# A change to a kernel

A Trainium2 kernel in Tile. Each change is traced through the code before it is run; then its result is given, and at the end why.

## The inputs

From the reference program:

~~~python
D_MODEL = 2048
BATCH = 1
SEQ = 256
DEPTH = 2
N_MIXERS = 2
N_ATTN_LAYERS = (DEPTH + N_MIXERS - 1) // N_MIXERS
N_RNN_LAYERS = DEPTH // N_MIXERS
GRID_W = 64
ROPE_THETA = 10000.0
HEAD_DIM = 128
N_Q_HEADS = D_MODEL // HEAD_DIM
N_KV_HEADS = 4
GQA_GROUP = N_Q_HEADS // N_KV_HEADS
Q_BLOCK = 128
ROPE_AXIS_DIM = HEAD_DIM // 2
ROPE_FREQS = ROPE_AXIS_DIM // 2
QKV_DIM = (N_Q_HEADS + 2 * N_KV_HEADS) * HEAD_DIM
D_RNN = D_MODEL
RNN_BLOCK_W = 256
RNN_BLOCKS = D_RNN // RNN_BLOCK_W
CONV_W = 4
CONV_LEFT = 2
CONV_RIGHT = CONV_W - 1 - CONV_LEFT
LRU_C = 8.0
D_FF = -(-8 * D_MODEL // (3 * 256)) * 256
EPS = 1e-6
kernel_name = "hybrid_axial_gqa_rglru_encoder"
_drawn_inputs = setup_inputs
def setup_inputs(seed: int = 0) -> dict:
    key = jax.random.key(seed)
    ks = jax.random.split(key, 24)
    f32 = jnp.float32
    def nrm(k, shape, fan_in):
        return jax.random.normal(k, shape, f32) * (fan_in ** -0.5)
    def small(k, shape, scale=0.01):
        return jax.random.normal(k, shape, f32) * scale
    u = jax.random.uniform(ks[15], (N_RNN_LAYERS, 2, D_RNN), f32, minval=0.9, maxval=0.999)
    s_lam = u ** (1.0 / LRU_C)
    rnn_lambda = jnp.log(s_lam) - jnp.log1p(-s_lam)
    return {
        "x": jax.random.normal(ks[0], (BATCH, SEQ, D_MODEL), f32),
        "norm_mix": 1.0 + small(ks[1], (DEPTH, D_MODEL), 0.02),
        "norm_ffn": 1.0 + small(ks[2], (DEPTH, D_MODEL), 0.02),
        "attn_w_qkv": nrm(ks[3], (N_ATTN_LAYERS, D_MODEL, QKV_DIM), D_MODEL),
        "attn_q_gain": 1.0 + small(ks[4], (N_ATTN_LAYERS, HEAD_DIM), 0.02),
        "attn_k_gain": 1.0 + small(ks[5], (N_ATTN_LAYERS, HEAD_DIM), 0.02),
        "attn_w_o": nrm(ks[6], (N_ATTN_LAYERS, N_Q_HEADS * HEAD_DIM, D_MODEL), N_Q_HEADS * HEAD_DIM),
        "rnn_w_in": nrm(ks[7], (N_RNN_LAYERS, D_MODEL, 2 * D_RNN), D_MODEL),
        "rnn_conv_w": nrm(ks[8], (N_RNN_LAYERS, CONV_W, D_RNN), CONV_W),
        "rnn_conv_b": small(ks[9], (N_RNN_LAYERS, D_RNN)),
        "rnn_w_a": nrm(ks[10], (N_RNN_LAYERS, 2, RNN_BLOCKS, RNN_BLOCK_W, RNN_BLOCK_W), RNN_BLOCK_W),
        "rnn_b_a": small(ks[11], (N_RNN_LAYERS, 2, D_RNN)),
        "rnn_w_i": nrm(ks[12], (N_RNN_LAYERS, 2, RNN_BLOCKS, RNN_BLOCK_W, RNN_BLOCK_W), RNN_BLOCK_W),
        "rnn_b_i": small(ks[13], (N_RNN_LAYERS, 2, D_RNN)),
        "rnn_lambda": rnn_lambda,
        "rnn_w_out": nrm(ks[14], (N_RNN_LAYERS, D_RNN, D_MODEL), D_RNN),
        "ffn_w_gate": nrm(ks[16], (DEPTH, D_MODEL, D_FF), D_MODEL),
        "ffn_w_up": nrm(ks[17], (DEPTH, D_MODEL, D_FF), D_MODEL),
        "ffn_w_down": nrm(ks[18], (DEPTH, D_FF, D_MODEL), D_FF),
    }
def setup_inputs(seed=0):
    import zlib
    import numpy as np
    out = dict(_drawn_inputs(seed))
    spreads = {}
    factors = {'norm_mix': 3.765,
     'norm_ffn': 2.669,
     'attn_q_gain': 8.0,
     'attn_k_gain': 8.0,
     'rnn_b_a': 44.938,
     'rnn_b_i': 32.626,
     'rnn_conv_b': 3.228}
    for name, (base, spread) in spreads.items():
        noise = np.random.default_rng([zlib.crc32(name.encode()), seed]).standard_normal(out[name].shape)
        drawn = base * np.exp(spread * noise) if base else spread * noise
        out[name] = __import__('jax').numpy.asarray(drawn.astype(out[name].dtype))
    for name, factor in factors.items():
        out[name] = (out[name] * factor).astype(out[name].dtype)
    return out
~~~

## The kernel

This version passes the check below.

~~~python
from contextlib import ExitStack
from functools import partial
import numpy as np
import concourse.bacc as bacc
import concourse.bass as bass
import concourse.tile as tile
from concourse import mybir
from concourse._compat import with_exitstack
from concourse.bass_utils import run_bass_kernel_spmd
F32 = mybir.dt.float32
F32R = mybir.dt.float32r
AF = mybir.ActivationFunctionType
ALU = mybir.AluOpType
AX = mybir.AxisListType
P = 128
S = 256
D = 2048
KT = D // P
NQ = 16
NKV = 4
GROUP = NQ // NKV
NBLK = 8
DFF = 5632
PARTS = [16, 14, 14]
HALF = 8
COMMON = {"ss", "sq", "nv", "nr", "rsq_t", "fg", "fu"}
EPS = 1e-6
LRU_C = 8.0
GRID_W = 64
GELU_C = 0.7978845608028654
WHEN = (20, 23, 24, 36, 39, 42, 46, 50, 54, 66, 67, 69, 71, 73)
WHEN_LAST = (11, 13, 14, 22, 24, 27, 28, 29, 30, 33, 34, 35, 36, 37)
PK = {}
_o = 0
for _n, _w in (
    ("norm_mix", 32), ("norm_ffn", 32), ("conv_w", 64), ("conv_b", 16),
    ("b_a", 32), ("b_i", 32), ("lam", 32), ("gains", 4),
):
    PK[_n] = _o
    _o += _w
PKW = _o
@with_exitstack
def trunk(ctx, tc, w, out):
    nc = tc.nc
    act, dve, pool, pe, sync = nc.scalar, nc.vector, nc.gpsimd, nc.tensor, nc.sync
    cst = ctx.enter_context(tc.tile_pool(name="cst", bufs=1))
    wp = ctx.enter_context(tc.tile_pool(name="wp", bufs=3))
    xp = ctx.enter_context(tc.tile_pool(name="xp", bufs=16))
    tp = ctx.enter_context(tc.tile_pool(name="tp", bufs=2))
    scope = [tp]
    ps_a = ctx.enter_context(tc.tile_pool(name="ps_a", bufs=4, space=bass.MemoryType.PSUM))
    ps_m = ctx.enter_context(tc.tile_pool(name="ps_m", bufs=4, space=bass.MemoryType.PSUM))
    uid = [0]
    def nm(s):
        uid[0] += 1
        return f"{s}_{uid[0]}"
    def tmp(tag, shape=(P, S), dt=F32, bufs=2):
        pl = tp if tag in COMMON else scope[-1]
        return pl.tile(list(shape), dt, tag=tag, name=nm(tag), bufs=bufs)
    def load_w(src, kt, pieces=1):
        parts = []
        for a in range(0, kt, HALF):
            n = min(HALF, kt - a)
            raw = wp.tile([P, HALF, P], F32, tag="raw", name=nm("raw"), bufs=6)
            hi = wp.tile([P, HALF, P], F32R, tag="hi", name=nm("hi"), bufs=5)
            lo = wp.tile([P, HALF, P], F32R, tag="lo", name=nm("lo"), bufs=5)
            for i in range(0, n, n // pieces):
                sl = slice(i, i + n // pieces)
                if pieces > 1:
                    k = (a + i) // 4
                    sync.dma_start(out=xq[k], in_=w["x"][:, 4 * k : 4 * k + 4, :])
                sync.dma_start(out=raw[:, sl, :], in_=src[:, a + i : a + sl.stop, :])
                act.copy(hi[:, sl, :], raw[:, sl, :])
                dve.tensor_tensor(lo[:, sl, :], raw[:, sl, :], hi[:, sl, :].bitcast(F32), ALU.subtract)
            parts += [(hi[:, i, :], lo[:, i, :]) for i in range(n)]
        return parts
    order = [(w["w_qkv"][h % 24], KT) for h in range(NQ, NQ + 24)]
    order += [(w["w_o"][j], KT) for j in range(KT)]
    def ffn_order(l):
        at = np.cumsum([0] + PARTS)
        units = [[(w[f"w_{m}{l}"][i], KT) for m in ("gate", "up")] for i in range(at[-1])]
        seq = units[: at[1]]
        for p, n in enumerate(PARTS):
            more = units[at[p + 1] : at[p + 2]] if p + 1 < len(PARTS) else []
            seq += more[:1] + [[(w[f"w_down{l}_{p}"][j], n) for j in range(KT)]] + more[1:]
        return sum(seq, [])
    order += ffn_order(0)
    for b in range(-1, NBLK):
        xin = range(2 * b + 2, 2 * b + 4) if b + 1 < NBLK else []
        yin = range(KT + 2 * b, KT + 2 * b + 2) if b >= 0 else []
        order += [(w["w_in"][c], KT) for c in (*xin, *yin)]
    order += [(w["w_out"][j], KT) for j in range(KT)]
    order += ffn_order(1)
    loaded = []
    taken = [0]
    def chunk(ahead=1):
        n = taken[0]
        taken[0] += 1
        while len(loaded) < min(n + 1 + ahead, len(order)):
            loaded.append(load_w(*order[len(loaded)], pieces=1 if loaded else 2))
        got, loaded[n] = loaded[n], None
        return got
    clock = [0]
    waiting = []
    def later(delay, fn):
        waiting.append((clock[0] + delay, fn))
    def step():
        clock[0] += 1
        due = [i for i, (t, _) in enumerate(waiting) if t <= clock[0]]
        if due:
            waiting.pop(due[0])[1]()
    def flush():
        while waiting:
            waiting.pop(0)[1]()
    def new_acc():
        return ps_a.tile([P, 2 * S], F32, tag="acc", name=nm("acc"))
    def blocks(acc, wt, xs, k0, k1):
        for k in range(k0, k1):
            hi, lo = wt[k]
            pe.matmul(acc, hi, xs[k], start=(k == 0), stop=False)
            pe.matmul(acc[:, S:], lo, xs[k][:, :S], start=False, stop=(k == len(wt) - 1))
            step()
    def project(wt, xs):
        acc = new_acc()
        blocks(acc, wt, xs, 0, len(wt))
        return acc
    def project_sum(wt, xs):
        acc = new_acc()[:, :S]
        for k, (hi, lo) in enumerate(wt):
            pe.matmul(acc, hi, xs[k][:, :S], start=(k == 0), stop=False)
            pe.matmul(acc, hi, xs[k][:, S:], start=False, stop=False)
            pe.matmul(acc, lo, xs[k][:, :S], start=False, stop=(k == len(wt) - 1))
            step()
        return acc
    def evac(acc, tag):
        t = tmp(tag)
        act.copy(t, acc[:, S:])
        dve.tensor_tensor(t, acc[:, :S], t, ALU.add)
        return t
    def split(dst, src):
        dve.tensor_copy(dst[:, :S], src)
        dve.tensor_tensor(dst[:, S:], src, dst[:, :S].bitcast(F32), ALU.subtract)
    xq = [cst.tile([P, 4, S], F32, tag=f"x{k}", name=f"x{k}") for k in range(KT // 4)]
    x_sb = [xq[k // 4][:, k % 4, :] for k in range(KT)]
    pk = cst.tile([P, PKW], F32, tag="pk", name="pk")
    at = ctx.enter_context(ExitStack())
    ap = at.enter_context(tc.tile_pool(name="ap", bufs=2))
    scope.append(ap)
    cn = ap.tile([P, 2 * S + 2 * P], F32, tag="cn", name="cn", bufs=1)
    ones = cst.tile([P, P], F32, tag="ones", name="ones")
    eps_t = cst.tile([P, 1], F32, tag="eps", name="eps_t")
    act.dma_start(out=pk, in_=w["pk"])
    pool.memset(ones, 1.0)
    pool.memset(eps_t, EPS)
    rope_c, rope_s = cn[:, :S], cn[:, S : 2 * S]
    ident, perm = cn[:, 2 * S : 2 * S + P], cn[:, 2 * S + P :]
    def col(name, i):
        o = PK[name] + i
        return pk[:, o : o + 1]
    class Norm:
        def __init__(self, gname, gofs):
            self.g = (gname, gofs)
            self.xs = []
            self.ss = tmp("ss", bufs=1)
        def add(self, k):
            self.scale(k)
            self.square(k, pool)
        def scale(self, k):
            g = col(self.g[0], self.g[1] + k)
            t = xp.tile([P, 2 * S], F32R, tag="xg", name=nm("xg"), bufs=16)
            act.activation(t[:, :S], x_sb[k], AF.Copy, scale=g)
            dve.scalar_tensor_tensor(t[:, S:], x_sb[k], g, t[:, :S].bitcast(F32), ALU.mult, ALU.subtract)
            self.xs.append(t)
        def square(self, k, eng):
            sq = self.ss if k == 0 else tmp("sq", bufs=4)
            if eng is act:
                act.activation(sq, x_sb[k], AF.Square)
            else:
                eng.tensor_tensor(sq, x_sb[k], x_sb[k], ALU.mult)
            if k:
                pool.tensor_tensor(self.ss, self.ss, sq, ALU.add)
        def finish_later(self):
            later(10, self.finish)
        def finish(self):
            pst = ps_m.tile([P, 2 * S], F32, tag="pm", name=nm("pm"))
            pe.matmul(pst[:, :S], ones, self.ss, start=True, stop=True)
            self.v = tmp("nv", bufs=1)
            dve.tensor_scalar(self.v, pst[:, :S], 1.0 / D, EPS, ALU.mult, ALU.add)
            self.r = rsqrt(self.v, "nr")
    def rsqrt(v, tag):
        r = tmp(tag)
        t = tmp("rsq_t")
        table_act(t, v, AF.Ln)
        table_act(r, t, AF.Exp, scale=-0.5)
        dve.tensor_tensor(t, v, r, ALU.mult)
        dve.scalar_tensor_tensor(t, t, -0.5, r, ALU.mult, ALU.mult)
        dve.scalar_tensor_tensor(r, t, 1.5, r, ALU.add, ALU.mult)
        return r
    def add_residual(j, acc, norm):
        dve.tensor_tensor(x_sb[j], x_sb[j], acc[:, :S], ALU.add)
        dve.tensor_tensor(x_sb[j], x_sb[j], acc[:, S:], ALU.add)
        if norm is not None:
            norm.add(j)
    prev = [None]
    def table_op(i):
        if prev[0] is not None:
            tc.add_manual_dep(
                i.ins, prev[0].ins.name,
                mybir.DependencyInfo(mybir.DependencyClass.NoSync, mybir.DependencyReason.DATA),
                reason="activation tables",
            )
        prev[0] = i
    def table_act(*a, **k):
        table_op(act.activation(*a, **k))
    def ln_exp_tables():
        table_op(act.preload_act_table_set("natural_log_exp_and_others"))
    ln_exp_tables()
    n0 = Norm("norm_mix", 0)
    first = chunk(0)
    for k in range(KT):
        n0.scale(k)
    for k in range(KT):
        n0.square(k, act if k % 2 else pool)
    act.dma_start(out=cn, in_=w["cn"])
    eb = ap.tile([P, S], F32, tag="eb", name="eb", bufs=1)
    def first_rms():
        n0.finish()
        dve.tensor_scalar(eb, n0.v, EPS, None, ALU.mult)
    acc0 = project(first, n0.xs)
    later(20, first_rms)
    rope = []
    for i, sc in ((0, float(P) ** -0.5), (2, 1.0)):
        c = ap.tile([P, S], F32, tag=f"rc{i}", name=f"rc{i}", bufs=1)
        s = ap.tile([P, S], F32, tag=f"rs{i}", name=f"rs{i}", bufs=1)
        dve.tensor_scalar(c, rope_c, col("gains", i), sc, ALU.mult, ALU.mult)
        dve.tensor_scalar(s, rope_s, col("gains", i + 1), sc, ALU.mult, ALU.mult)
        rope.append((c, s))
    def head_norm_rope(acc, tabs, dst, then=None, delay=6):
        c, s = tabs
        y = evac(acc, "hy")
        sq = tmp("hsq")
        act.activation(sq, y, AF.Square)
        a = tmp("ha")
        pool.tensor_tensor(a, y, c, ALU.mult)
        def stage():
            pst = ps_m.tile([P, 2 * S], F32, tag="pm", name=nm("pm"))
            pe.matmul(pst[:, :S], ones, sq, start=True, stop=True)
            pe.matmul(pst[:, S:], perm, y, start=True, stop=True)
            v = tmp("hv")
            dve.scalar_tensor_tensor(v, pst[:, :S], 1.0 / P, eb, ALU.mult, ALU.add)
            f = rsqrt(v, "hf")
            b = tmp("hb")
            dve.tensor_tensor(b, pst[:, S:], s, ALU.mult)
            pool.tensor_tensor(a, a, b, ALU.add)
            dve.tensor_tensor(dst, a, f, ALU.mult)
            if then:
                later(14, then)
        later(delay, stage)
    kT = [ap.tile([P, S], F32, tag=f"kT{h}", name=f"kT{h}", bufs=1) for h in range(NKV)]
    vt = [ap.tile([P, 2, P], F32, tag=f"vt{h}", name=f"vt{h}", bufs=1) for h in range(NKV)]
    for h in range(NKV):
        acc = project(chunk(), n0.xs) if h else acc0
        head_norm_rope(acc, rope[1], kT[h], delay=10 if h else 24)
    lam = pk[:, PK["lam"] : PK["lam"] + 32]
    cs = cst.tile([P, 32], F32, tag="cs", name="cs")
    ncs = cst.tile([P, 32], F32, tag="ncs", name="ncs")
    e, s, s2, q = (tmp(f"lr{i}", (P, 32), bufs=1) for i in range(4))
    dve.tensor_scalar(s, lam, -1.0, None, ALU.mult)
    dve.tensor_tensor(e, lam, s, ALU.max)
    table_act(e, e, AF.Exp, scale=-1.0)
    dve.tensor_scalar(s2, e, 2.0, None, ALU.add)
    dve.reciprocal(s2, s2)
    dve.tensor_tensor(e, e, s2, ALU.mult)
    dve.tensor_tensor(s2, e, e, ALU.mult)
    dve.tensor_scalar(q, s2, 2.0 / 15.0, 2.0 / 13.0, ALU.mult, ALU.add)
    for d in (11, 9, 7, 5, 3, 1):
        dve.tensor_tensor(q, q, s2, ALU.mult)
        dve.tensor_scalar(q, q, 2.0 / d, None, ALU.add)
    dve.tensor_tensor(q, q, e, ALU.mult)
    dve.scalar_tensor_tensor(q, s, 0.0, q, ALU.max, ALU.add)
    dve.tensor_scalar(cs, q, LRU_C, None, ALU.mult)
    dve.tensor_scalar(ncs, q, -LRU_C, None, ALU.mult)
    def value(h, acc):
        t = evac(acc, "hy")
        dve.tensor_tensor(t, t, n0.r, ALU.mult)
        def stage():
            pst = ps_m.tile([P, 2 * S], F32, tag="pm", name=nm("pm"))
            for a in range(2):
                pe.transpose(pst[:, a * P : (a + 1) * P], t[:, a * P : (a + 1) * P], ident)
            act.copy(vt[h][:].rearrange("p a d -> p (a d)"), pst[:, :S])
        later(9, stage)
    for h in range(NKV):
        value(h, project(chunk(), n0.xs))
    def attend(h, acc, dst):
        q = tmp("hq")
        g = h // GROUP
        def scores():
            sc = ps_m.tile([P, 2, S], F32, tag="pm", name=nm("pm"))
            for a in range(2):
                pe.matmul(sc[:, a, :], q[:, a * P : (a + 1) * P], kT[g], start=True, stop=True)
            mx = tmp("mx", (P, 2))
            dve.tensor_reduce(mx, sc, AX.X, ALU.max, negate=True)
            pr = tmp("pr", (P, 2, S))
            sm = tmp("sm", (P, 2))
            for a in range(2):
                table_act(pr[:, a, :], sc[:, a, :], AF.Exp, bias=mx[:, a : a + 1], accum_out=sm[:, a : a + 1])
            rs = tmp("rs", (P, 2))
            dve.reciprocal(rs, sm)
            for a in range(2):
                dve.tensor_scalar(pr[:, a, :], pr[:, a, :], rs[:, a : a + 1], None, ALU.mult)
            def turn():
                pt = ps_m.tile([P, 2, S], F32, tag="pm", name=nm("pm"))
                for b in range(2):
                    for a in range(2):
                        pe.transpose(pt[:, b, a * P : (a + 1) * P], pr[:, a, b * P : (b + 1) * P], ident)
                pT = tmp("pT", (P, 2, S))
                act.copy(pT, pt)
                def values():
                    po = ps_m.tile([P, 2 * S], F32, tag="pm", name=nm("pm"))
                    for b in range(2):
                        pe.matmul(po[:, :S], vt[g][:, b, :], pT[:, b, :], start=(b == 0), stop=(b == 1))
                    split(dst, po[:, :S])
                later(6, values)
            later(11, turn)
        head_norm_rope(acc, rope[0], q, scores)
    def act_tile():
        return xp.tile([P, 2 * S], F32R, tag="act", name=nm("act"), bufs=18)
    o_t = [act_tile() for _ in range(NQ)]
    for h in range(NQ):
        attend(h, project(chunk(h < NQ - 1), n0.xs), o_t[h])
    nf = Norm("norm_ffn", 0)
    head = [(new_acc(), chunk(1 - j)) for j in range(2)]
    for acc, wt in head:
        blocks(acc, wt, o_t, 0, 12)
    flush()
    at.close()
    scope.pop()
    for j in range(KT):
        if j < 2:
            acc, wt = head[j]
            blocks(acc, wt, o_t, 12, KT)
        else:
            acc = project(chunk(), o_t)
        add_residual(j, acc, nf)
    nf.finish_later()
    def ffn(l, norm, nxt):
        def unit(i, last=False):
            g = evac(project(chunk(), norm.xs), "fg")
            dve.tensor_tensor(g, g, norm.r, ALU.mult)
            table_act(g, g, AF.Silu)
            pool.tensor_tensor(g, g, norm.r, ALU.mult)
            if last:
                u = tmp("fu")
                dve.tensor_tensor(u, project_sum(chunk(), norm.xs), g, ALU.mult)
            else:
                u = evac(project(chunk(), norm.xs), "fu")
                dve.tensor_tensor(u, u, g, ALU.mult)
            h = act_tile()
            split(h, u)
            return h
        bounds = np.cumsum([0] + PARTS)
        hid = [unit(i) for i in range(PARTS[0])]
        for p, n in enumerate(PARTS):
            last = p == len(PARTS) - 1
            cur = hid
            hid = [] if last else [unit(bounds[p + 1])]
            for j in range(KT):
                if last and j == KT - 1:
                    dve.tensor_tensor(x_sb[j], x_sb[j], project_sum(chunk(), cur), ALU.add)
                    if nxt is not None:
                        nxt.add(j)
                else:
                    add_residual(j, project(chunk(), cur), nxt if last else None)
                if last and nxt is None:
                    sync.dma_start(out=out[:, j, :], in_=x_sb[j])
            if not last:
                hid += [unit(i, i == DFF // P - 1) for i in range(bounds[p + 1] + 1, bounds[p + 2])]
        if nxt is not None:
            nxt.finish_later()
    nr = Norm("norm_mix", KT)
    ffn(0, nf, nr)
    rt = ctx.enter_context(ExitStack())
    scope.append(rt.enter_context(tc.tile_pool(name="rp", bufs=2)))
    def conv_branch(ct):
        acc = project_sum(chunk(), nr.xs)
        b = tmp("cb", (P, S + 4))
        pool.memset(b[:, 0:2], 0.0)
        pool.memset(b[:, S + 2 : S + 4], 0.0)
        dve.tensor_tensor(b[:, 2 : S + 2], acc, nr.r, ALU.mult)
        xc = tmp("xc", bufs=4)
        act.activation(xc, b[:, 0:S], AF.Identity, bias=col("conv_b", ct), scale=col("conv_w", ct))
        for k in range(1, 4):
            dve.scalar_tensor_tensor(xc, b[:, k : k + S], col("conv_w", KT * k + ct), xc, ALU.mult, ALU.add)
        xs = tmp("xs", (P, 2 * S), F32R, bufs=4)
        split(xs, xc)
        return xc, xs
    def gelu_branch(ct):
        acc = project_sum(chunk(), nr.xs)
        y = tmp("fg")
        dve.tensor_tensor(y, acc, nr.r, ALU.mult)
        t = tmp("fu")
        pool.tensor_tensor(t, y, y, ALU.mult)
        pool.tensor_scalar(t, t, 0.044715, 1.0, ALU.mult, ALU.add)
        pool.tensor_tensor(t, t, y, ALU.mult)
        return y, t
    def load_gates(b, i):
        raw = tmp("graw", (P, HALF, P), bufs=1)
        hi = tmp("ghi", (P, HALF, P), F32R, bufs=1)
        lo = tmp("glo", (P, HALF, P), F32R, bufs=1)
        sync.dma_start(out=raw, in_=w["w_gates"][b, :, HALF * i : HALF * i + HALF, :])
        act.copy(hi, raw)
        pool.tensor_tensor(lo, raw, hi[:].bitcast(F32), ALU.subtract)
        return hi, lo
    class Block:
        def __init__(self, b):
            self.b = b
            self.gw = {}
            self.xcs, self.ys, self.gls = [], [], []
            self.gate, self.th, self.hs = {}, {}, {}
        def load(self, i):
            self.gw[i] = load_gates(self.b, i)
        def gelu(self):
            for y, t in self.ys:
                table_act(t, t, AF.Tanh, scale=GELU_C)
                gl = tmp("gl")
                pool.tensor_scalar(t, t, 0.5, 0.5, ALU.mult, ALU.add)
                pool.tensor_tensor(gl, y, t, ALU.mult)
                self.gls.append(gl)
        def gates(self, g):
            b = self.b
            hi, lo = self.gw[g // 2]
            pst = ps_m.tile([P, 2 * S], F32, tag="pm", name=nm("pm"))
            for j in range(2):
                o = pst[:, j * S : (j + 1) * S]
                for k in range(2):
                    m = 4 * (g % 2) + 2 * k + j
                    x = self.xcs[k][1]
                    pe.matmul(o, hi[:, m, :], x[:, :S], start=(k == 0), stop=False)
                    pe.matmul(o, hi[:, m, :], x[:, S:], start=False, stop=False)
                    pe.matmul(o, lo[:, m, :], x[:, :S], start=False, stop=(k == 1))
            for j in range(2):
                bias = col("b_a" if g < 2 else "b_i", (g % 2) * KT + 2 * b + j)
                sg = tmp(f"sg{g}")
                table_act(sg, pst[:, j * S : (j + 1) * S], AF.Sigmoid, bias=bias)
                if g >= 2:
                    pool.tensor_tensor(sg, sg, self.xcs[j][0], ALU.mult)
                else:
                    self.th[g, j] = tmp("th", bufs=4)
                    c = g * KT + 2 * b + j
                    table_act(self.th[g, j], sg, AF.Tanh, scale=cs[:, c : c + 1])
                self.gate[g, j] = sg
        def decay(self, d, j):
            a, th, c = self.gate[d, j], self.th[d, j], d * KT + 2 * self.b + j
            table_act(a, a, AF.Exp, scale=ncs[:, c : c + 1])
            q = tmp("aq")
            pool.tensor_tensor(q, a, a, ALU.mult)
            dve.scalar_tensor_tensor(th, q, 1.0, th, ALU.add, ALU.mult)
        def scan(self, d, j):
            a, th = self.gate[d, j], self.th[d, j]
            table_act(th, th, AF.Sqrt)
            dve.tensor_tensor(th, th, self.gate[2 + d, j], ALU.mult)
            h = tmp("h")
            if d == 0:
                dve.tensor_tensor_scan(h, a, th, 0.0, ALU.mult, ALU.add)
            else:
                dve.tensor_tensor_scan(h[:, ::-1], a[:, ::-1], th[:, ::-1], 0.0, ALU.mult, ALU.add)
            self.hs[d] = h
            if d == 1:
                h = self.hs[0]
                pool.tensor_tensor(h, h, self.hs[1], ALU.add)
                pool.tensor_tensor(h, h, self.gls[j], ALU.mult)
                split(g_t[2 * self.b + j], h)
    g_t = [act_tile() for _ in range(KT)]
    units = [(d, j) for j in range(2) for d in range(2)]
    blk = nxt = None
    for b in range(-1, NBLK):
        blk, nxt = nxt, Block(b + 1) if b + 1 < NBLK else None
        if blk:
            when = WHEN if nxt else WHEN_LAST
            work = [partial(blk.gates, 0), partial(blk.gates, 1), partial(blk.load, 1)]
            work += [partial(blk.gates, 2), partial(blk.gates, 3)]
            work += [partial(blk.decay, *u) for u in units]
            work += [blk.gelu]
            work += [partial(blk.scan, *u) for u in units]
            for t, fn in zip(when, work):
                later(t, fn)
        if nxt:
            nxt.xcs = [conv_branch(2 * b + 2 + i) for i in range(2)]
            later(WHEN[4] - 2 * KT if blk else 0, partial(nxt.load, 0))
        if blk:
            blk.ys = [gelu_branch(2 * b + i) for i in range(2)]
    nf = Norm("norm_ffn", KT)
    head = [(new_acc(), chunk(1 - j)) for j in range(2)]
    for acc, wt in head:
        blocks(acc, wt, g_t, 0, KT - 2)
    flush()
    rt.close()
    scope.pop()
    for j in range(KT):
        if j < 2:
            acc, wt = head[j]
            blocks(acc, wt, g_t, KT - 2, KT)
        else:
            acc = project(chunk(), g_t)
        add_residual(j, acc, nf)
    nf.finish_later()
    ffn(1, nf, None)
def _tiles(a):
    k, n = a.shape
    return np.ascontiguousarray(a.reshape(k // P, P, n // P, P).transpose(2, 1, 0, 3))
def _feat(a):
    return a.reshape(-1, P).T
def _consts():
    f = np.float32
    nf = P // 4
    freqs = f(10000.0) ** (-np.arange(nf, dtype=f) / f(nf))
    p = np.arange(P)
    t = np.arange(S)
    axis, half, fr = p // 64, (p % 64) // 32, freqs[p % 32]
    pos = np.where(axis[:, None] == 0, (t // GRID_W)[None, :], (t % GRID_W)[None, :]).astype(f)
    ang = pos * fr[:, None]
    sgn = np.where(half == 0, f(-1.0), f(1.0))[:, None]
    eye = np.eye(P, dtype=f)
    return np.ascontiguousarray(np.concatenate([np.cos(ang), np.sin(ang) * sgn, eye, eye[p ^ 32]], 1).astype(f))
def kernel(**inp):
    inp = {k: np.asarray(v) for k, v in inp.items()}
    swap = np.arange(P) ^ 32
    gq, gk = inp["attn_q_gain"][0], inp["attn_k_gain"][0]
    pk = np.concatenate(
        [
            _feat(inp["norm_mix"]), _feat(inp["norm_ffn"]), _feat(inp["rnn_conv_w"][0]),
            _feat(inp["rnn_conv_b"][0]), _feat(inp["rnn_b_a"][0]), _feat(inp["rnn_b_i"][0]),
            _feat(inp["rnn_lambda"][0]), np.stack([gq, gq[swap], gk, gk[swap]], 1),
        ],
        1,
    )
    arr = {
        "x": np.ascontiguousarray(inp["x"][0].reshape(S, KT, P).transpose(2, 1, 0)),
        "pk": np.ascontiguousarray(pk),
        "cn": _consts(),
        "w_qkv": _tiles(inp["attn_w_qkv"][0]),
        "w_o": _tiles(inp["attn_w_o"][0]),
        "w_in": _tiles(inp["rnn_w_in"][0]),
        "w_out": _tiles(inp["rnn_w_out"][0]),
    }
    gates = np.concatenate([inp["rnn_w_a"][0], inp["rnn_w_i"][0]], 0)
    gates = gates.reshape(4, NBLK, 2, P, 2, P).transpose(1, 3, 0, 2, 4, 5)
    arr["w_gates"] = np.ascontiguousarray(gates).reshape(NBLK, P, 16, P)
    for l in range(2):
        arr[f"w_gate{l}"] = _tiles(inp["ffn_w_gate"][l])
        arr[f"w_up{l}"] = _tiles(inp["ffn_w_up"][l])
        r0 = 0
        for p, n in enumerate(PARTS):
            arr[f"w_down{l}_{p}"] = _tiles(inp["ffn_w_down"][l][r0 * P : (r0 + n) * P])
            r0 += n
    nc = bacc.Bacc("TRN2", target_bir_lowering=False, num_devices=1)
    w = {n: nc.dram_tensor(f"in_{n}_dram", a.shape, F32, kind="ExternalInput").ap() for n, a in arr.items()}
    out = nc.dram_tensor("out_0_dram", (P, KT, S), F32, kind="ExternalOutput").ap()
    with tile.TileContext(nc, schedule_with_timeline_sim=True) as tc:
        with tc.manual_schedule(engines={mybir.EngineType.PE}):
            trunk(tc, w, out)
    r = run_bass_kernel_spmd(nc, [{f"in_{n}_dram": a for n, a in arr.items()}], core_ids=[0])
    got = np.asarray(r.results[0]["out_0_dram"])
    return np.ascontiguousarray(got.transpose(2, 1, 0)).reshape(1, S, D)
~~~

## The check

Each version is built for the chip and then run in the instruction-level simulator with its race detector on. The run must end, and the outputs must be finite and agree with the reference within bounds. A version can fail by a data race, a semaphore race, a deadlock, NaN or inf, wrong values, a read of memory that it has not written, or a refusal by the build. The simulator fills memory that was never written with NaN and refuses most reads of bytes that still belong to an earlier tile. Tile gives a tile its slot at its first write; tiles of one tag take their slots in the order in which the code first writes them, while other ready work may be reordered; a deadlock over slots is found when the kernel is built. The race detector takes semaphore waits and drains, with what follows from them, as order. Queue order serves between TensorE's matmuls and transposes, except in the row-tile case below; on another engine it does not order a compute instruction's write after an earlier compute instruction's read, whatever the distance. It also counts as data races, when nothing orders them, two engines on one PSUM bank and 32-partition quadrant, reads included; two matmuls from different row tiles of one tiling mode into one bank and quadrant; and two Pool instructions in which different Q7 cores both read or both write the same 16 partitions, the cores being counted from each operand's start partition. A wait on an engine's compute instruction covers its earlier compute instructions. Most reads of SBUF or PSUM bytes last written under another tensor's name are refused, padding included.

## Change 1, to the kernel above

~~~diff
--- before.py
+++ after.py
@@ -28,6 +28,7 @@
 LRU_C = 8.0
 GRID_W = 64
 GELU_C = 0.7978845608028654
+GB = 2
 WHEN = (20, 23, 24, 36, 39, 42, 46, 50, 54, 66, 67, 69, 71, 73)
 WHEN_LAST = (11, 13, 14, 22, 24, 27, 28, 29, 30, 33, 34, 35, 36, 37)
 PK = {}
@@ -405,8 +406,8 @@
         return y, t
     def load_gates(b, i):
         raw = tmp("graw", (P, HALF, P), bufs=1)
-        hi = tmp("ghi", (P, HALF, P), F32R, bufs=1)
-        lo = tmp("glo", (P, HALF, P), F32R, bufs=1)
+        hi = tmp("ghi", (P, HALF, P), F32R, bufs=GB)
+        lo = tmp("glo", (P, HALF, P), F32R, bufs=GB)
         sync.dma_start(out=raw, in_=w["w_gates"][b, :, HALF * i : HALF * i + HALF, :])
         act.copy(hi, raw)
         pool.tensor_tensor(lo, raw, hi[:].bitcast(F32), ALU.subtract)
~~~

### Trace

1. The diff in order.
 - Hunk 1 adds the constant `GB = 2`; no buffer by itself.
 - Hunk 2 changes `bufs=1` to `bufs=GB` for tags `ghi` and `glo` in `load_gates`. Both are `(P, HALF, P)` in F32R, in the pool at `scope[-1]`. `graw`, the DMA, the two converting instructions and every index stay.

2. Name check. `GB` is defined at module level before `trunk` is called, and no other `GB` occurs; `GRID_W` and `GELU_C` are distinct. `tmp` passes `bufs` straight to `pl.tile`. This closes.

3. Which pool pays? `ghi` and `glo` are not in `COMMON`, so `tmp` takes `scope[-1]`. `load_gates` runs only from `Block.load`, queued by `later` in the recurrent phase and run by `step` or `flush` before `rt.close()`. The pool is therefore `rp`.

4. Does the second slot alter data order? First trip: block 0 has `later(0, partial(nxt.load, 0))`, which writes `graw`, `ghi`, `glo` slot 0. In the next round `load(1)` at delay 24 writes slot 1, while `gates(0)` and `gates(1)`, at 20 and 23, read slot 0 through `self.gw[0]`. Block 1's `load(0)` takes slot 0 again. Middle trip, block 4: `load(0)` in slot 0, `load(1)` in slot 1. Last, block 7: `load(0)` comes from the round before, `load(1)` at `WHEN_LAST` 14, ahead of `gates(2)` at 22. Each block makes two loads, so the parity is fixed.

5. Could a slot be rewritten while a matmul reads it? Slot 0 is rewritten one block later, after `gates(0)` and `gates(1)`, and Tile tracks the release of each tile over all accessors. Reuse is looser than with one slot. `graw` still has one slot; its next DMA waits for `act.copy(hi, raw)` and the Pool subtract, both of which now find free destinations sooner. No cycle of slots arises.

6. New operands? None: `act.copy` writes SBUF, and Pool's `tensor_tensor` reads `raw` and `hi` in SBUF and writes `lo` in SBUF. All start at partition 0, so each Q7 core stays on its own 16 partitions.

7. Space. A `(128, 8, 128)` four-byte tile is 8 × 128 × 4 = 4096 B per partition, so two extra slots add 8192 B. Does the recurrent phase have that much free? The pools open while `rp` is open are added up in bytes per partition, padded to 32.
 - `cst`: `x0`..`x3` 4 × 4096 = 16384; `pk` 244 × 4 = 976, padded 992; `ones` 512; `eps` 32; `cs` and `ncs` 256. Sum 18176.
 - `wp`: `raw` 6 × 4096, `hi` 5 × 4096, `lo` 5 × 4096 = 65536.
 - `xp`: `xg` 16 × 2048 = 32768; `act` 18 × 2048 = 36864. Sum 69632.
 - `tp`: `ss` 1024, `sq` 4096, `nv` 1024, `nr` 2048, `rsq_t` 2048, `fg` 2048, `fu` 2048. Sum 14336.
 - Subtotal 167680. `ap` is closed by `at.close()` before `rp` opens, so it does not count.

8. `rp` after the change: `cb` 260 × 4 = 1040, padded 1056, two = 2112; `xc` 4096; `xs` 4 × 2048 = 8192; `graw` 4096; `ghi` 8192; `glo` 8192; `gl` 2048; `sg0`..`sg3` 8 × 1024 = 8192; `th` 4096; `aq` 2048; `h` 2048. Sum 53312. Total 167680 + 53312 = 220992 B.

9. Against the limit. The Trainium skill's page "SBUF — State Buffer" gives 224 KiB active per partition on trn2, of which about 208 KiB is usable after the 16 KiB DMA-descriptor scratch: 212992 B. The changed kernel stands 8000 B above it. The earlier version totals 212800 B, which fits with 192 B to spare, in agreement with its passing. Unpadded tiles would save only some tens of bytes, far less than 8000.

10. Could the scratch be given up, since no DMA here is issued from Pool? Nothing in `bacc.Bacc("TRN2", target_bir_lowering=False, num_devices=1)` asks for that. The full 229376 B would hold the total, and this is the only doubt left.

11. Weighing. The double buffering is sound in order and slots, and no race or stale read is found. The space fault is met first, at allocation, on every schedule: `rp` needs 53312 B where 45312 B remain. The forecast is a refusal by the build for lack of SBUF.

Verdict before the run: the build refuses it (chance of passing: 5 in 100).

### Result

The version was refused by the build.

~~~text
ValueError: Not enough space for pool "rp" with 52.0625 kb per partition, max_allocated=0 in MemoryType.SB. There was 44.09375 kb per partition left
  Pool allocated at kernel.py:384
  line 562, in kernel: trunk(tc, w, out)
~~~

## Trying a fix

Step 9 found it: `rp` asks 52.0625 kb (53312 B), step 8's sum, with 44.09375 kb (45152 B) left, 160 B under step 11's figure. The repair must free 8160 B; two `raw` staging slots free 8192 B without touching the doubled `ghi` and `glo`.

~~~diff
--- before.py
+++ after.py
@@ -63,5 +63,5 @@
         for a in range(0, kt, HALF):
             n = min(HALF, kt - a)
-            raw = wp.tile([P, HALF, P], F32, tag="raw", name=nm("raw"), bufs=6)
+            raw = wp.tile([P, HALF, P], F32, tag="raw", name=nm("raw"), bufs=4)
             hi = wp.tile([P, HALF, P], F32R, tag="hi", name=nm("hi"), bufs=5)
             lo = wp.tile([P, HALF, P], F32R, tag="lo", name=nm("lo"), bufs=5)
~~~

`wp` shrinks by 8192 B, so 53344 B remain for the 53312 B of `rp`: 32 B to spare, as before change 1. The new risk is a slot deadlock with four `raw` slots. Each `raw` is last read by the copy and subtract inside `load_w`, and those wait only for `hi` and `lo` slots released by matmuls earlier in the code. No cycle arises, so a pass is likely. Chance of passing: 92 in 100.

The patched version passed the check.

The run confirms that the patch cures the fault, with `ghi` and `glo` still at two slots (not run on a chip). It gives up two `raw` slots that let weight loads run ahead. "wait only for" is false: the copy also waits for its DMA, and the subtract for the copy. Another place, untested: let `graw` share the `raw` tag of `wp`, with `bufs=5`.

## Why change 1 failed

The message shows the rule: a pool must fit in the space that the pools still open leave in each partition. This agrees closely with the roughly 208 KiB usable that the Trainium skill gives under "SBUF — State Buffer".

Before the change one slot each for `ghi` and `glo` kept `rp` inside that space. `ap` had already given its own back through `at.close()`.

On a chip. The build refuses this version, so no program exists and nothing reaches a chip.

The trace in hindsight. Steps 7 to 9 decided it: the pool sums of steps 7 and 8 hold, and the one for `rp` matches the message exactly.

Step 11 is false in "45312 B remain": the message gives 45152 B. Step 9 is false in "stands 8000 B above it" and "with 192 B to spare": the shortfall is 8160 B, and the spare was 32 B. If 212992 B is the exact limit, 160 B lie outside the listed tiles; the printed code does not show what takes them.

Step 10's doubt is settled: the full 229376 B was not on offer. The patched version passed with 8192 B taken from `wp`, so the check met no second fault behind the refusal.

To carry over. When a change raises `bufs` on a tag, enlarges a tile or adds a tag, add up in bytes all pools open at once against the usable space of a partition, and allow for a small amount the kernel's own tiles do not account for.
